# A change to a kernel

A Trainium2 kernel in raw Bass. Each change is traced through the code before it is run; then its result is given, and at the end why.

## The inputs

From the reference program:

~~~python
D_MODEL = 2048
BATCH = 1
SEQ = 256
DEPTH = 2
D_FOURIER = D_MODEL // 2
FOURIER_GROUPS = 8
FOURIER_GROUP_DIM = D_FOURIER // FOURIER_GROUPS
V_HEAD_DIM = 128
D_ATTN = D_MODEL // 2
N_HEADS = D_ATTN // V_HEAD_DIM
QK_NOPE_DIM = 128
QK_ROPE_DIM = 64
QK_HEAD_DIM = QK_NOPE_DIM + QK_ROPE_DIM
Q_LORA_RANK = D_MODEL // 4
KV_LORA_RANK = D_MODEL // 8
D_MIX = D_FOURIER + D_ATTN
IN_SPLITS = (D_FOURIER, D_FOURIER, Q_LORA_RANK, KV_LORA_RANK, QK_ROPE_DIM, D_ATTN)
D_IN = sum(IN_SPLITS)
ROPE_THETA = 10000.0
Q_BLOCK = 128
NORM_EPS = 1e-6
DEEPNORM_ALPHA = (2 * DEPTH) ** 0.25
DEEPNORM_BETA = (8 * DEPTH) ** -0.25
EPS = 1e-6
POOL_WINDOWS = (2, 4, 8, 16)
POOL_GROUPS = len(POOL_WINDOWS)
POOL_WIDTH = D_MODEL // 2
POOL_GC = POOL_WIDTH // POOL_GROUPS
DSA_HEADS = 16
DSA_HEAD_DIM = 64
DSA_WIDTH = DSA_HEADS * DSA_HEAD_DIM
IDX_HEADS = 16
IDX_DIM = 64
DSA_MAX_TOPK = 256
SWA_Q_HEADS = 32
SWA_KV_HEADS = 4
SWA_HEAD_DIM = 64
SWA_WIDTH = SWA_Q_HEADS * SWA_HEAD_DIM
def setup_inputs(seed=0):
    out = dict(first_inputs(seed))
    for name, value in second_inputs(seed + 1).items():
        if name != "x":
            out[name + "_2"] = value
    return out
def setup_inputs(seed=0):
    import zlib
    import numpy as np
    out = dict(_drawn_inputs(seed))
    spreads = {}
    factors = {'b_ada': 4.751,
     'q_norm': 8.0,
     'w_q_b': 3.031,
     'kv_norm': 8.0,
     'even_norm_2': 3.85,
     'even_pool_scale_2': 8.0,
     'even_q_gain_2': 8.0,
     'even_k_gain_2': 8.0,
     'odd_norm_2': 8.0,
     'odd_q_gain_2': 8.0,
     'odd_k_gain_2': 8.0,
     'odd_sinks_2': 34.63}
    for name, (base, spread) in spreads.items():
        noise = np.random.default_rng([zlib.crc32(name.encode()), seed]).standard_normal(out[name].shape)
        drawn = base * np.exp(spread * noise) if base else spread * noise
        out[name] = jnp.asarray(drawn.astype(out[name].dtype))
    for name, factor in factors.items():
        out[name] = (out[name] * factor).astype(out[name].dtype)
    return out
~~~

## The kernel

This version passes the check below. Parts that the changes do not touch are left out, as marked.

~~~python
import math
from collections import Counter
from contextlib import ExitStack
import numpy as np
import concourse.bass as bass
from concourse import mybir
F32 = mybir.dt.float32
F32R = mybir.dt.float32r
I32 = mybir.dt.int32
ALU = mybir.AluOpType
ACT = mybir.ActivationFunctionType
AX = mybir.AxisListType
D = 2048
S = 256
KT = D // 128
EPS = 1e-6
# ... lines 17 to 20 left out
SC = 1.0 / math.sqrt(192.0)
NSTG = 5
NSPLIT = 4
AHEAD = 3
# ... lines 25 to 33 left out
PLACE = dict(qn=16, kvn=24, ps=28, en=36, on=52, even_q_gain_2=68, even_k_gain_2=69, odd_q_gain_2=70, odd_k_gain_2=71)
NV = 72
class Free:
    def __init__(self, bufs):
        self.free = [(b, ()) for b in bufs]
    def get(self):
        return self.free.pop(0)
    def put(self, b, *signals):
        self.free.append((b, signals))
class Plan:
    def __init__(self):
# ... lines 45 to 47 left out
        self.jobs = []
        self.banks = Free([0, 1])
        self.pairs = Free([0, 1, 2])
        self.tmps = Free([0, 1])
        self.his = Free(range(NSPLIT))
        self.los = Free(range(NSPLIT))
        self.stgs = Free(range(NSTG))
        self.accs = Free([0, 1])
        self.pbuf = Free([0, 1, 2])
        self.ptbuf = Free([0, 1])
        self.rbuf = Free([0, 1, 2, 3])
        self.pt2buf = Free([0, 1, 2, 3])
# ... lines 60 to 74 stand in the diff
        return (name, self.count[name])
    def step(self, kind, **s):
        self.order.append((kind, s))
        return s
    def small(self, n):
        if self.sm_at + n > 512:
            self.sm_at = 0
        self.sm_at += n
        return self.sm_at - n
# ... lines 84 to 104 left out
    def now(self, bufs):
        while not bufs.free:
            self.round()
        return bufs.get()
# ... lines 109 to 114 left out
    def prep(self, job):
# ... lines 116 to 120 left out
        if job["mode"] == "split":
            hi, hfree = self.his.get()
            lo, lfree = self.los.get()
            job["hi"], job["lo"] = hi, lo
            a, b = self.tick("hi"), self.tick("lo")
            self.step("split", slot=slot, n=job["n"], hi=hi, lo=lo, ld=ld, hfree=hfree, lfree=lfree, hi_done=a)
            self.stgs.put(slot, b)
            job["split"] = b
        elif job["mode"] == "ada":
            job["dve"](job)
# ... lines 131 to 140 stand in the diff
                    j["mm"](j)
                if j.get("post"):
                    j["post"]()
                if j["mode"] != "ada":
                    self.round()
                    self.round()
    def group(self, cols, units, post, pre=None, late=None):
        g = {}
        n = sum(c[2] for c in cols)
        for q in range(8):
            src, at = [], 0
            for (w, c0, m) in cols:
                src.append((at, m, w, 2 * q, c0))
                at += m
            def body(job, q=q):
                if q == 0:
# ... lines 157 to 163 stand in the diff
                self.mm_last = tok
            def done():
                free = post(g["pair"], g["mm"])
                if callable(free):
                    self.later = lambda: self.pair_put(g["pair"], *free())
                else:
                    self.pair_put(g["pair"], *free)
            self.jobs.append(dict(mode="split", src=src, n=n, mm=body, pre=pre if q == 0 else late if q == 3 else None,
                                  post=done if q == 7 else None))
    def direct(self, nk, src, units, base, post, Tk, pre=None):
        g = {}
        nq = nk // 2
        for q in range(nq):
            def body(job, q=q):
# ... lines 178 to 181 left out
                self.step("direct", q=q, nk=nk, pair=g["pair"], free=free, ld=job["ld"], lat=Tk["lat"], slot=job["slot"],
                          units=units, base=base)
# ... lines 184 to 188 left out
            self.jobs.append(dict(mode="raw", src=src(q), n=src(q)[0][1], mm=body, pre=pre if q == 0 else None,
                                  post=done if q == nq - 1 else None))
    def ada(self, l, c0, n):
        st, out = {}, []
        per = 1024 // n
        for q in range(KT // per):
# ... lines 195 to 204 left out
            def fin():
# ... lines 206 to 208 left out
                if c0 < 2 * D:
# ... lines 210 to 212 left out
                    self.step("ada_col", bank=b, free=fr, n=n, per=per, a=st["a"], acc=acc, mm=mm, f=f, o=48 * l + f,
                              add=c0 >= D, mod_free=self.mod_free)
# ... lines 215 to 217 left out
                else:
                    for g in range(n // 512):
                        b, fr = self.now(self.banks)
                        mm, u = self.tick("ada_mm"), self.tick("gate_row")
                        gg = c0 // 512 + g - 8
                        self.step("ada_row", bank=b, free=fr, n=n, per=per, a=st["a"], acc=acc, mm=mm, g=g, gg=gg,
                                  r=48 * l + f + 4 * g, gate_free=self.gate_free[gg])
                        self.gate[gg] = u
                        self.banks.put(b, u)
                self.accs.put(st["a"], mm)
# ... lines 228 to 274 stand in the diff
                self.y_split(range(6), mm)
                return lambda: gate(pair, mm)
            return gate(pair, mm)
        def gate(pair, mm):
            free = []
            for j in range(2):
                b0 = blocks[2 * j]
                self.drain(lambda: self.z[b0] is not None and self.z[b0 + 1] is not None)
                i, ifree = self.now(self.tmps)
# ... lines 284 to 290 left out
    def y_split(self, qs, last):
        c = None
        for q in qs:
            hh, c = self.tick("h_hi"), self.tick("h_lo")
# ... lines 295 to 302 left out
        self.z_free = c
        for k in range(KT):
            self.z[k] = None
    def out_post(self, l, g):
        def post(pair, mm):
            free = []
            for t in range(2):
# ... lines 310 to 312 left out
                if l < 2:
                    i, ifree = self.now(self.tmps)
                    x, st = self.tick("out_x"), self.tick("out_stat")
# ... lines 316 to 319 left out
                elif l == 2:
                    i, ifree = self.now(self.tmps)
                    sq = self.tick("sumsq")
# ... lines 323 to 328 left out
            return free
        return post
    def w_out(self, l, w):
        for g in range(4):
            def late(g=g):
# ... lines 334 to 340 stand in the diff
        w = f"w_in{l}"
        Tk, arf = {}, []
        def begin():
            arf.extend(self.ar)
            Tk["fm"] = self.tick("fm_landed", 16)
            self.step("mla_begin", l=l, free=tuple(arf))
        def raw_post(first, n):
            def post(pair, mm):
# ... lines 349 to 362 left out
        def rope(dst, x, name):
# ... lines 364 to 369 left out
            i, ifree = yield from self.take(self.tmps)
# ... lines 371 to 375 left out
        def latents():
# ... lines 377 to 386 left out
            i, ifree = yield from self.take(self.tmps)
# ... lines 388 to 403 left out
        def u_post(j):
            def post(pair, mm):
# ... lines 406 to 412 left out
        def fourier(g):
# ... lines 414 to 417 left out
            i, ifree = yield from self.take(self.pbuf)
# ... lines 419 to 531 left out
        mm = self.tick("sm_mm")
        self.step("sm_mm", layer=kind, h=h, banks=[b0, b1], free=[f0, f1], q=qtok, k=ktok)
        yield
        L, nm, nmx, ss, es, ex, d = ([None, None] for _ in range(7))
# ... lines 536 to 551 left out
        for _ in range(SLACK):
# ... lines 553 to 567 left out
        mm = self.tick("sv_mm")
# ... lines 569 to 578 left out
        mm = None
# ... lines 580 to 602 left out
    def k_norm(self, parts, sq, raw, gq, gk, Tk, second=False):
# ... lines 604 to 744 left out
    def odd(self):
# ... lines 746 to 767 left out
        def q_post(j):
            def post(pair, mm):
# ... lines 770 to 788 left out
    def interleave(self, n0, extra, n1, some):
        body = self.jobs[n0:]
        del self.jobs[n0:]
        out, e = [], 0
        for i, j in enumerate(body):
            due = some * (i + 1) / n1 if i < n1 else some + (len(extra) - some) * (i + 1 - n1) / (len(body) - n1)
            while e < len(extra) and e < due:
                out.append(extra[e])
                e += 1
# ... lines 798 to 810 stand in the diff
        self.banks.put(0, ("ca", 1))
# ... lines 812 to 818 stand in the diff
            for i, j in enumerate(held):
                self.jobs.append(j)
                self.jobs.extend(more[i * 16 // 6:(i + 1) * 16 // 6])
            if not held:
                self.jobs.extend(more)
# ... lines 824 to 830 stand in the diff
                    self.zw = self.h[KT - 1]
            first[2 * q]["pre"] = pre0
            held = [first[8 * g + 2 * q + i] for g in range(3) for i in range(2)]
        def setup_bias():
            b, fr = self.banks.get()
            self.step("bias", bank=b, free=fr)
# ... lines 837 to 848 left out
        n0 = len(self.jobs)
        self.jobs.extend(rest)
        self.w_out(0, "w_out0")
        ex = []
        for c0 in (2 * D, 2 * D + 1024):
            ex += self.ada(0, c0, 1024)
# ... lines 855 to 883 stand in the diff
        return self
def unit(kind, bk, off, c0, n=128, t=0):
    return dict(kind=kind, bk=bk, off=off, c0=c0, n=n, t=t)
A4 = [unit("A", j // 2, (j % 2) * S, j * 128) for j in range(4)]
B2 = [unit("B", t, 0, 0, 512, t) for t in range(2)]
UQ = [unit("A", 0, 0, 0), unit("A", 0, S, 128), unit("A", 1, 0, 256)]
# ... lines 890 to 893 left out
    def wait_ge(self, signal):
        if signal is None:
            return
        name, v = signal
        if self.passed.get(name, 0) < v:
            self.passed[name] = v
            self.eng.wait_ge(SEM[name], v)
    def wait_all(self, signals):
        for s in signals:
            self.wait_ge(s)
SEM = {}
def build(nc, A):
    with ExitStack() as ctx:
        def sb(name, shape, dt=F32):
            return ctx.enter_context(nc.sbuf_tensor(name, shape, dt))
# ... lines 909 to 919 left out
        X = sb("X", [128, 2, D])
        Hh = sb("Hh", [128, KT, S], F32R)
        Hl = sb("Hl", [128, KT, S], F32R)
        Z = sb("Z", [128, KT, S])
        GT = sb("GT", [128, D])
        AC = sb("AC", [128, D])
        TMP = [sb(f"TMP{i}", [128, 512]) for i in range(2)]
# ... lines 927 to 939 left out
        VEC = sb("VEC", [128, 80])
# ... lines 941 to 943 left out
        MOD = sb("MOD", [128, 32])
        IB = sb("IB", [128, 3])
        INVF, BLK = IB[:, 0:1], IB[:, 1:3]
        STA = sb("STA", [128, 2, 4, 6])
# ... lines 948 to 950 left out
        SS2 = sb("SS2", [128, 8])
        PM = [ctx.enter_context(nc.psum_tensor(f"PM{i}", [128, 512], F32)) for i in range(4)]
# ... lines 953 to 956 left out
        XN = Z[:, :, :].rearrange("p k s -> p (k s)").rearrange("p (t n) -> p t n", t=2)
# ... lines 958 to 963 left out
        def ar(o, n):
            return AR[:, o:o + n]
        def sm(o, n):
            return SM[:, o:o + n]
        def bcast(ap, n):
            return bass.AP(ap.tensor, ap.offset, [list(ap.ap[0]), [0, n]])
        def two(t):
            return t.rearrange("p (t n) -> p t n", t=2)
# ... lines 972 to 995 left out
        const, vec, rope_tab = ("const_landed", 144), ("vec", 1), ("rope_tab", 2)
# ... lines 997 to 1017 left out
        def gpsimd(e):
            q = Queue(e)
            e.dma_start(BRW[:, :], A["b_ada"].rearrange("l (b p) -> (l b) p", p=128)).then_inc(SEM["brw_landed"], 16)
# ... lines 1021 to 1035 left out
            e.dma_start(AR[0:1, 512:768].bitcast(I32), A["positions"]).then_inc(SEM["pos_landed"], 16)
            e.dma_start(AR[0:32, 384:416], A["rel_bias_2"]).then_inc(SEM["rel_landed"], 16)
            e.dma_start(SNK[:, :], bass.AP(A["odd_sinks_2"].tensor, 0, [[0, 128], [1, 32]])).then_inc(SEM["rel_landed"], 16)
# ... lines 1039 to 1041 left out
            for kind, s in plan.order:
# ... lines 1043 to 1045 left out
                elif kind == "mla_begin":
                    q.wait_all(s["free"])
                    e.dma_start(ar(FM, 1024).rearrange("p (g d) -> p g d", g=8),
                                A["w_fmix"][s["l"]].rearrange("g c d -> c g d")).then_inc(SEM["fm_landed"], 16)
                elif kind == "ln_load":
                    q.wait_ge(s["scores"])
                    for o, v in ((0, A["ln_g"]), (D, A["ln_b"])):
                        src = bass.AP(v.tensor, s["l"] * D, [[0, 128], [1, D]])
                        e.dma_start(ar(o, D), src).then_inc(SEM["ln_landed"], 16)
                elif kind == "even_begin":
# ... lines 1056 to 1058 left out
                    e.dma_start(GT[:, :].rearrange("p (g n) -> p g n", g=8),
                                A["even_pool_w_2"][0].rearrange("g (c p) d -> p (g c) d", p=128)).then_inc(SEM["pw_landed"], 16)
                    q.wait_ge(("scr_landed", 16))
                    toeplitz(ar(T0, 4096), 0, 16)
                elif kind == "odd_begin":
# ... lines 1064 to 1069 left out
                    for h in range(32):
# ... lines 1071 to 1073 left out
                        e.tensor_tensor(t, t, ar(WM, 256), ALU.add).then_inc(SEM["toep_masked"], 1)
                elif kind == "out" and s["l"] == 3:
                    t, cs = s["t"], slice(s["g"] * 512, (s["g"] + 1) * 512)
                    q.wait_ge(s["done"])
                    e.dma_start(A["out"][0, t * 128:(t + 1) * 128, cs], X[:, t, cs]).then_inc(SEM["out_landed"], 16)
        def tensor(e):
# ... lines 1080 to 1082 left out
            def mm(out, l, r, start, stop):
                return e.matmul(out, l, r, start=start, stop=stop, skip_group_check=True)
            for kind, s in plan.order:
                if "bank" in s and kind != "setup":
                    B = PB[s["bank"]]
                if kind == "mm":
                    q.wait_all(s["free"])
# ... lines 1090 to 1096 stand in the diff
                        for u in s["units"]:
                            b = PM[2 * s["pair"] + u["bk"]]
                            first = k == 0 and u["bk"] not in opened
                            opened.add(u["bk"])
                            wh, wl = (W[:, kk, u["c0"]:u["c0"] + u["n"]] for W in (H, L))
                            if u["kind"] == "A":
# ... lines 1103 to 1106 left out
                            else:
                                out = b[:, u["off"]:u["off"] + u["n"]]
                                tk = slice(u["t"] * 128, u["t"] * 128 + 128)
# ... lines 1110 to 1113 left out
                elif kind == "direct":
# ... lines 1115 to 1117 left out
                    W = stg[s["slot"]]
                    ins = None
                    for kk in range(2):
                        k = 2 * s["q"] + kk
                        opened = set()
                        for u in s["units"]:
                            b = PM[2 * s["pair"] + u["bk"]]
                            first = k == 0 and u["bk"] not in opened
# ... lines 1126 to 1135 left out
                elif kind == "ada_col":
# ... lines 1137 to 1139 left out
                    nb, per = s["n"] // 128, s["per"]
# ... lines 1141 to 1211 left out
                elif kind == "fc_mm":
                    q.wait_ge(s["fs"])
                    q.wait_all(s["free"])
                    T = pbuf(s["buf"])
# ... lines 1216 to 1242 left out
                elif kind == "pt_mm":
                    q.wait_ge(s["d"])
                    q.wait_all(s["free"])
                    P = pbuf(s["buf"])
# ... lines 1247 to 1296 left out
                elif kind == "qsum":
# ... lines 1298 to 1300 left out
                    k, nb = s["k"], s["nb"]
# ... lines 1302 to 1332 left out
                elif kind == "kn_sum":
                    q.wait_ge(s["sq"])
# ... lines 1335 to 1348 left out
        def scalar(e):
            q = Queue(e)
            q.wait_ge(("c_mm", 1))
            e.activation(CA[:, :], PB[0][:, 0:16], ACT.Tanh, scale=0.5).then_inc(SEM["c_tanh"], 1)
            def act(out, x, f=ACT.Copy, **k):
                return e.activation(out, x, f, **k)
            for kind, s in plan.order:
                if "bank" in s and kind != "setup":
                    B = PB[s["bank"]]
                if "pair" in s:
                    P0, P1 = PM[2 * s["pair"]], PM[2 * s["pair"] + 1]
                if kind == "split":
# ... lines 1361 to 1363 left out
                    act(whi[s["hi"]][:, :, 0:n], stg[s["slot"]][:, :, 0:n]).then_inc(SEM["hi"], 1)
# ... lines 1365 to 1373 left out
                elif kind == "trans":
                    if s["q"] % 2:
                        q.wait_ge(s["mm"])
                        q.wait_all(s["tfree"])
                        q.wait_all(s["need"])
                        for kk in range(2):
                            k = 2 * s["q"] + kk
                            out, pin = TMP[s["tmp"]][:, kk * S:(kk + 1) * S], B[:, kk * S:(kk + 1) * S]
                            if s["how"] == "mod":
                                ins = act(out, pin, ACT.Identity, bias=MOD[:, k:k + 1], scale=MOD[:, 16 + k:17 + k])
                            else:
                                q.wait_ge(vec)
# ... lines 1386 to 1411 stand in the diff
                    act(TMP[s["tmp"]][:, :], (P0, P1)[s["j"]][:, :], ACT.Tanh, scale=0.5).then_inc(SEM["gate_tanh"], 1)
                elif kind == "y_split":
                    sl = slice(2 * s["q"], 2 * s["q"] + 2)
                    q.wait_all(s["y"])
                    q.wait_ge(s["last"])
                    act(Hh[:, sl, :], Z[:, sl, :]).then_inc(SEM["h_hi"], 1)
                elif kind == "out" and s["l"] == 2:
# ... lines 1419 to 1421 left out
                    act(TMP[s["tmp"]][:, :], X[:, t, g * 512:(g + 1) * 512], ACT.Square,
                        accum_out=SS2[:, 4 * t + g:4 * t + g + 1]).then_inc(SEM["sumsq"], 1)
                elif kind == "raw_out":
                    q.wait_ge(s["raw"])
                    act(ar(SQ + s["o"], S), ar(RAW + s["o"], S), ACT.Square).then_inc(SEM["raw_sq"], 1)
# ... lines 1427 to 1444 left out
                elif kind == "fw":
                    q.wait_ge(s["mm"])
                    q.wait_ge(s["zw"])
# ... lines 1448 to 1461 left out
                elif kind == "exp":
                    q.wait_ge(s["nmx"])
                    q.wait_all(s["bfree"])
                    for t in range(2):
                        ins = act(pbuf(s["buf"])[:, t * S:(t + 1) * S], B[:, t * S:(t + 1) * S], ACT.Exp,
                                  bias=sm(s["nm"] + t, 1), scale=SC, accum_out=sm(s["ss"] + t, 1))
# ... lines 1468 to 1472 left out
                elif kind == "av":
                    q.wait_ge(s["mm"])
                    q.wait_ge(s["zw"])
                    act(Z[:, 8 + s["h"], :], B[:, 0:S]).then_inc(SEM["av"], 1)
                elif kind == "sm_exp":
                    q.wait_ge(s["nmx"])
                    L = rbuf(s["buf"])
# ... lines 1480 to 1485 left out
                elif kind == "smt":
                    q.wait_ge(s["mm"])
                    q.wait_all(s["bfree"])
                    act(pt2(s["layer"], s["buf"]), B[:, 0:384]).then_inc(SEM["smt"], 1)
                elif kind == "sv":
                    q.wait_ge(s["mm"])
                    q.wait_ge(s["zw"])
                    act(Z[:, s["zb"], :], B[:, 0:S]).then_inc(SEM["sv"], 1)
                elif kind == "qsq":
                    q.wait_ge(s["q"])
                    q.wait_all(s["bfree"])
                    act(ar(SQ2 + s["buf"] * 512, S), ar(s["src"], S), ACT.Square).then_inc(SEM["qsq"], 1)
# ... lines 1498 to 1536 left out
        def vector(e):
            q = Queue(e)
            own = [0]
            def seen(ins):
                own[0] += 1
                ins.then_inc(SEM["ve"], 1)
                return ("ve", own[0])
            def stt(out, in0, scalar, in1, op0, op1):
                return e.scalar_tensor_tensor(out=out, in0=in0, scalar=scalar, in1=in1, op0=op0, op1=op1)
            def rsqrt(v, y, t, ready, last="ve"):
                q.wait_ge(ready)
                a = seen(e.tensor_scalar(y.bitcast(I32), v.bitcast(I32), -0.5, 1597463007.0, ALU.mult, ALU.add))
                for i in range(3):
                    q.wait_ge(a)
                    a = seen(e.tensor_tensor(t, y, y, ALU.mult))
                    q.wait_ge(a)
                    a = seen(stt(t, t, -0.5, v, ALU.mult, ALU.mult))
                    q.wait_ge(a)
                    ins = stt(y, t, 1.5, y, ALU.add, ALU.mult)
                    if i == 2 and last != "ve":
                        ins.then_inc(SEM[last], 1)
                        return None
                    a = seen(ins)
                return a
# ... lines 1561 to 1564 left out
            def setup(s):
                b1, b2, b3 = (PB[b] for b in s["bank"])
                q.wait_ge(("set_mm", 1))
                e.tensor_copy(VEC[:, 0:NV], b1[:, 0:NV]).then_inc(SEM["vec"], 1)
# ... lines 1569 to 1592 left out
            def meanvar(s, last, ready):
                mv, v = sm(s["mv"], 4), sm(s["v"], 2)
                q.wait_ge(ready)
                for t in range(2):
                    a = seen(e.bn_aggr(mv[:, 2 * t:2 * t + 2], STA[:, t, :, :]))
                q.wait_ge(a)
                a = seen(e.tensor_scalar(v, mv[:, 1::2], EPS, None, ALU.add))
                return rsqrt(v, sm(s["y"], 2), sm(s["t"], 2), a, last)
            for kind, s in plan.order:
                if "bank" in s and kind != "setup":
                    B = PB[s["bank"]]
                if "pair" in s:
                    P0, P1 = PM[2 * s["pair"]], PM[2 * s["pair"] + 1]
                if kind == "split":
# ... lines 1607 to 1610 left out
                    e.tensor_tensor(wlo[s["lo"]][:, :, 0:n], stg[s["slot"]][:, :, 0:n], whi[s["hi"]][:, :, 0:n].bitcast(F32),
                                    ALU.subtract).then_inc(SEM["lo"], 1)
# ... lines 1613 to 1624 left out
                elif kind == "ada_col":
                    nb, f, o = s["n"] // 128, s["f"], s["o"]
                    dst = MOD[:, f:f + nb]
                    q.wait_ge(s["mm"])
                    q.wait_ge(("bias", 1))
                    q.wait_ge(s["mod_free"])
                    ins = e.tensor_tensor(dst, B[:, 0:nb], BCL[:, o:o + nb], ALU.add)
                    if s["add"]:
                        q.wait_ge(seen(ins))
                        ins = e.tensor_scalar(dst, dst, 1.0, None, ALU.add)
                    ins.then_inc(SEM["mod"], 1)
                elif kind == "bias":
                    q.wait_ge(("bias_mm", 1))
                    e.tensor_copy(BCL[:, :], B[:, 0:96]).then_inc(SEM["bias"], 1)
                elif kind == "setup":
                    setup(s)
                elif kind == "trans":
                    T = TMP[s["tmp"]]
                    if s["q"] % 2 == 0:
                        q.wait_ge(s["mm"])
                        q.wait_all(s["tfree"])
                        q.wait_all(s["need"])
                        for kk in range(2):
                            k = 2 * s["q"] + kk
                            out, pin = T[:, kk * S:(kk + 1) * S], B[:, kk * S:(kk + 1) * S]
                            if s["how"] == "mod":
                                ins = e.tensor_scalar(out, pin, MOD[:, 16 + k:17 + k], MOD[:, k:k + 1], ALU.mult, ALU.add)
                            else:
                                q.wait_ge(vec)
                                o = PLACE[s["how"]] + k
                                ins = e.tensor_scalar(out, pin, VEC[:, o:o + 1], None, ALU.mult)
                        ins.then_inc(SEM["tr_even"], 1)
                    sl = slice(2 * s["q"], 2 * s["q"] + 2)
                    q.wait_ge(s["hh"])
                    q.wait_ge(s["aff"])
# ... lines 1660 to 1686 stand in the diff
                    q.wait_ge(s["ln"])
                    for t in range(2):
# ... lines 1689 to 1695 stand in the diff
                    q.wait_ge(s["th"])
                    stt(T[:, :], T[:, :], 1.0, pb[:, :], ALU.add, ALU.mult).then_inc(SEM["gate_in"], 1)
                    q.wait_ge(s["pr"])
                    q.wait_all(s["z"])
                    stt(zz, T[:, :], 0.5, zz, ALU.mult, ALU.mult).then_inc(SEM["gate_y"], 1)
                elif kind == "y_split":
                    sl = slice(2 * s["q"], 2 * s["q"] + 2)
                    q.wait_ge(s["hh"])
                    q.wait_ge(s["last"])
                    q.wait_all(s["y"])
                    e.tensor_tensor(Hl[:, sl, :], Z[:, sl, :], Hh[:, sl, :].bitcast(F32), ALU.subtract).then_inc(SEM["h_lo"], 1)
                elif kind == "out":
# ... lines 1708 to 1710 left out
                    if s["l"] < 2:
                        T = TMP[s["tmp"]]
# ... lines 1713 to 1717 left out
                        stt(x, x, ALPHA, T[:, :], ALU.mult, ALU.add).then_inc(SEM["out_x"], 1)
                        q.wait_ge(s["sum"])
                        e.bn_stats(STA[:, t, g, :], x).then_inc(SEM["out_stat"], 1)
                    else:
                        e.tensor_tensor(x, pb[:, :], x, ALU.add).then_inc(SEM["out_in"], 1)
# ... lines 1723 to 1727 left out
                elif kind == "rope":
# ... lines 1729 to 1736 left out
                    e.tensor_tensor(dst, dst, T[:, 0:S], ALU.add).then_inc(SEM["rope"], 1)
# ... lines 1738 to 1749 left out
                        ins = e.tensor_scalar(TMP[s["tmp"]][:, c * 128:(c + 1) * 128], IDN[:, :], y[:, c:c + 1], None, ALU.mult)
                    ins.then_inc(SEM["lat_diag"], 1)
                elif kind == "lat":
                    q.wait_ge(s["mm"])
                    q.wait_ge(vec)
# ... lines 1755 to 1760 left out
                elif kind == "fw":
# ... lines 1762 to 1765 left out
                    e.tensor_tensor(Z[:, g, 1:128], Z[:, g, 1:128], B[:, 129:256], ALU.add).then_inc(SEM["fw_z"], 1)
# ... lines 1767 to 1781 left out
                    e.tensor_scalar(sm(s["nm"], 2), sm(s["m"], 2), -SC, None, ALU.mult).then_inc(SEM["score_max"], 1)
                elif kind == "prob":
                    P = pbuf(s["buf"])
# ... lines 1785 to 1852 left out
                        ins = e.tensor_scalar(TMP[s["tmp"]][:, c * 128:(c + 1) * 128], IDN[:, :], y[:, c:c + 1], None, ALU.mult)
# ... lines 1854 to 1994 left out
~~~

## The check

Each version is built for the chip and then run in the instruction-level simulator with its race detector on. The run must end, and the outputs must be finite and agree with the reference within bounds. A version can fail by a data race, a semaphore race, a deadlock, NaN or inf, wrong values, a read of memory that it has not written, or a refusal by the build. The simulator fills memory that was never written with NaN and refuses most reads of bytes that still belong to an earlier tile.

## Change 1, to the kernel above

~~~diff
--- before.py
+++ after.py
@@ -60,15 +60,18 @@
         self.sqbuf = Free([0, 1])
         self.sm_at = 0
         self.h = [None] * KT
+        self.h_hi = [None] * KT
         self.z = [None] * KT
         self.y = [None] * KT
         self.x = {}
+        self.xn = [None] * 4
+        self.norm = None
         self.mod = {}
         self.gate = [None] * 4
         self.gate_free = [None] * 4
         self.h_free = self.z_free = self.zw = self.mod_free = None
         self.ar = ()
-        self.mm_last = self.ln = self.later = self.pool_mm = self.toep = None
+        self.mm_last = self.ln_in = self.later = self.pool_mm = self.toep = None
         self.ss = None
     def tick(self, name, by=1):
         self.count[name] += by
@@ -131,10 +134,12 @@
     def run(self):
         n = len(self.jobs)
         for i in range(n + AHEAD):
+            j = self.jobs[i - AHEAD] if i >= AHEAD else {}
+            if j.get("first"):
+                j["first"]()
             if i < n:
                 self.prep(self.jobs[i])
             if i >= AHEAD:
-                j = self.jobs[i - AHEAD]
                 if j.get("pre"):
                     j["pre"]()
                 if j.get("mm"):
@@ -157,7 +162,8 @@
                     g["pair"], g["free"] = self.pairs.get()
                 tok = self.tick("mm")
                 self.step("mm", q=q, pair=g["pair"], free=g["free"] if q == 0 else (), split=job["split"],
-                          hi=job["hi"], lo=job["lo"], units=units, h=[self.h[2 * q], self.h[2 * q + 1]])
+                          hi=job["hi"], lo=job["lo"], units=units, h=[self.h[2 * q], self.h[2 * q + 1]],
+                          h_hi=[self.h_hi[2 * q], self.h_hi[2 * q + 1]] if job.get("fresh") else None)
                 self.his.put(job["hi"], tok)
                 self.los.put(job["lo"], tok)
                 g["mm"] = tok
@@ -228,47 +234,49 @@
             src = (0, n, f"w_ada{l}", per * q, c0)
             out.append(dict(mode="ada", src=[src], n=n, dve=body, post=fin if q == KT // per - 1 else None))
         return out
-    def transposed(self, how, l, toks, qs=range(8)):
+    def transposed(self, how, l, qs):
         for q in qs:
+            toks = self.xn[q // 2]
             b, fr = self.now(self.banks)
             mm = self.tick("tr_mm")
             i, ifree = self.now(self.tmps)
             a, hh, c = self.tick("tr_even" if q % 2 == 0 else "tr_odd"), self.tick("h_hi"), self.tick("h_lo")
+            self.h_hi[2 * q] = self.h_hi[2 * q + 1] = hh
             need = [t for k in (2 * q, 2 * q + 1) for t in (self.mod[l, 4 + k // 4], self.mod[l, k // 4])] if how == "mod" else []
             self.step("trans", q=q, how=how, bank=b, free=fr, src=toks, mm=mm, tmp=i, tfree=ifree, need=need, aff=a,
                       hh=hh, h_free=self.h_free)
-            self.banks.put(b, a)
+            self.banks.put(b, *((a, hh) if q == 0 else (a,)))
             self.h[2 * q] = self.h[2 * q + 1] = c
             self.tmps.put(i, c)
-    def ln_to_h(self, x):
-        d, a = self.tick("xn0"), self.tick("xn1")
-        self.step("ln", x=x, mv=self.small(4), v=self.small(2), y=self.small(2), t=self.small(2), nb=self.small(1), nbt=self.tick("nb"),
-                  z_free=self.z_free)
-        return [d, a]
-    def mod_h(self, l, toks, qs=range(8)):
-        self.transposed("mod", l, toks, qs)
-        self.mod_free = self.h[KT - 1]
-    def rms_to_h(self, sst, ss, name):
-        yt = self.tick("rms_y")
-        d, a = self.tick("xn0"), self.tick("xn1")
-        self.step("rms", sst=sst, ss=ss, v=self.small(2), y=self.small(2), t=self.small(2), yt=yt, z_free=self.z_free)
-        self.transposed(name, None, [d, a])
+    def ln(self, x, post=None):
+        s = dict(mv=self.small(4), v=self.small(2), y=self.small(2), nb=self.small(1), t=self.small(2), nbt=self.tick("nb"))
+        self.step("ln", x=x, post=post, **s)
+        self.norm = dict(how="ln", ready=s["nbt"], y=s["y"], mv=s["mv"], nb=s["nb"], nm=post["nm"] if post else None)
+    def rms(self, sst, ss, nss):
+        y, yt = self.small(2), self.tick("rms_y")
+        self.step("rms", sst=sst, ss=ss, nss=nss, v=self.small(2), y=y, t=self.small(2), yt=yt)
+        self.norm = dict(how="rms", ready=yt, y=y)
+    def normed(self, cs):
+        for c in cs:
+            self.step("xn", c=c, z_free=self.z_free, **self.norm)
+            self.xn[c] = [self.tick("xn0"), self.tick("xn1")]
+    def mod_h(self, l, qs):
+        self.transposed("mod", l, qs)
+        self.mod_free = self.h[2 * qs[-1]]
     def post_norm(self, l):
-        s = dict(l=l, ln=self.ln, x=self.x[1, 3], mv=self.small(4), v=self.small(2), y=self.small(2), t=self.small(2), tmp=[])
-        ss = self.small(8) if l == 1 else None
-        tk = [self.tick("post_norm"), self.tick("post_norm")]
-        sq = None
-        if l == 1:
-            for t in range(2):
-                for g in range(4):
-                    i, ifree = self.now(self.tmps)
-                    sq = self.tick("sumsq")
-                    s["tmp"].append((i, ifree))
-                    self.tmps.put(i, sq)
-        self.step("post_norm", ss=ss, out=tk, **s)
-        self.ar = (tk[1],)
+        tk = [self.tick("post_norm") for _ in range(4)]
+        s = dict(l=l, ln=self.ln_in, x=self.x[1, 3], mv=self.small(4), v=self.small(2), y=self.small(2), t=self.small(2),
+                 z_free=self.z_free, out=tk)
+        if l == 0:
+            s.update(sum=self.small(1), nm=self.small(1), sq=self.small(1))
+            s["summed"], s["mean"], s["squared"] = self.tick("pn_sum"), self.tick("pn_mean"), self.tick("pn_sq")
+        else:
+            s["ss"] = self.small(4)
+            for _ in range(4):
+                s["squared"] = self.tick("sumsq")
+        self.ar = (tk[3],)
         self.h_free = self.mm_last
-        return tk, ss, sq
+        return self.step("post_norm", **s)
     def gate_post(self, blocks):
         def post(pair, mm):
             if blocks[-1] == KT - 1:
@@ -334,7 +342,7 @@
                 if g == 0:
                     self.y_rest()
                     if l < 2:
-                        self.ln = self.tick("ln_landed", 32)
+                        self.ln_in = self.tick("ln_landed", 32)
                         self.step("ln_load", l=l, scores=("score_mm", self.count["score_mm"]))
             self.group([(w, g * 512, 512)], B2, self.out_post(l, g), late=late)
     def mla(self, l):
@@ -798,13 +806,25 @@
             out.append(j)
         out += extra[e:]
         self.jobs.extend(out)
-    def lead(self, pre, layer):
+    def lead(self, first, trans, layer):
         n = len(self.jobs)
         begin = layer()
-        def both():
-            pre()
+        def lead():
+            first()
+            self.normed((0, 1))
+            trans((0, 1, 2))
             begin()
-        self.jobs[n]["pre"] = both
+        def more(q):
+            if q < 3:
+                self.normed((q + 1,))
+            trans((q + 2,))
+            if q == 5:
+                self.zw = self.h[KT - 1]
+        self.jobs[n]["first"] = lead
+        for q in range(8):
+            self.jobs[n + q]["fresh"] = True
+        for q in range(1, 6):
+            self.jobs[n + q]["pre"] = lambda q=q: more(q)
         return n
     def whole(self):
         self.banks.get()
@@ -812,7 +832,8 @@
         begin0 = self.mla(0)
         first, rest = self.jobs[0:24], self.jobs[24:]
         del self.jobs[:]
-        tk0 = self.ln_to_h(("x_landed", 32))
+        self.ln(("x_landed", 32))
+        self.normed(range(4))
         held = []
         for q in range(5):
             more = self.ada(0, q * 512, 512) + self.ada(0, D + q * 512, 512) if q < 4 else []
@@ -824,7 +845,7 @@
             if q == 4:
                 break
             def pre0(q=q):
-                self.mod_h(0, tk0, (2 * q, 2 * q + 1))
+                self.mod_h(0, (2 * q, 2 * q + 1))
                 if q == 0:
                     begin0()
                 if q == 3:
@@ -855,29 +876,25 @@
         for c0 in (0, 1024, D, D + 1024):
             ex += self.ada(1, c0, 1024)
         self.interleave(n0, ex, 52, 74)
-        def pre1():
-            tk, _, _ = self.post_norm(0)
-            t2 = self.ln_to_h(tk[1])
-            self.mod_h(1, t2)
-            self.zw = self.h[KT - 1]
-        n1 = self.lead(pre1, lambda: self.mla(1))
+        def norm1():
+            p = self.post_norm(0)
+            self.ln(p["out"][3], p)
+        n1 = self.lead(norm1, lambda qs: self.mod_h(1, qs), lambda: self.mla(1))
         self.w_out(1, "w_out1")
         ex = []
         for c0 in (2 * D, 2 * D + 1024):
             ex += self.ada(1, c0, 1024)
-        self.interleave(n1 + 4, ex, 72, 32)
-        def pre2():
-            tk, ss, st = self.post_norm(1)
-            self.rms_to_h(st, ss, "en")
-            self.zw = self.h[KT - 1]
-        self.lead(pre2, self.even)
+        self.interleave(n1 + 6, ex, 70, 32)
+        def norm2():
+            p = self.post_norm(1)
+            self.rms(p["squared"], p["ss"], 4)
+        self.lead(norm2, lambda qs: self.transposed("en", None, qs), self.even)
         self.w_out(2, "even_w_out")
-        def pre3():
+        def norm3():
             self.ar = (self.mm_last,)
             self.h_free = self.mm_last
-            self.rms_to_h(self.x[1, 3], None, "on")
-            self.zw = self.h[KT - 1]
-        self.lead(pre3, self.odd)
+            self.rms(self.x[1, 3], None, 8)
+        self.lead(norm3, lambda qs: self.transposed("on", None, qs), self.odd)
         self.w_out(3, "odd_w_out")
         self.run()
         self.drain()
@@ -1090,7 +1107,31 @@
                     q.wait_ge(s["split"])
                     H, L = whi[s["hi"]], wlo[s["lo"]]
                     ins = None
-                    for kk in range(2):
+                    for kk in range(2) if s["h_hi"] else ():
+                        k = 2 * s["q"] + kk
+                        q.wait_ge(s["h_hi"][kk])
+                        opened = set()
+                        for u in s["units"]:
+                            b = PM[2 * s["pair"] + u["bk"]]
+                            first = k == 0 and u["bk"] not in opened
+                            opened.add(u["bk"])
+                            for W in (H, L):
+                                w = W[:, kk, u["c0"]:u["c0"] + u["n"]]
+                                if u["kind"] == "A":
+                                    mm(b[0:u["n"], u["off"]:u["off"] + S], w, Hh[:, k, :], first and W is H, False)
+                                else:
+                                    tk = slice(u["t"] * 128, u["t"] * 128 + 128)
+                                    mm(b[:, u["off"]:u["off"] + u["n"]], Hh[:, k, tk], w, first and W is H, False)
+                        q.wait_ge(s["h"][kk])
+                        for u in s["units"]:
+                            b = PM[2 * s["pair"] + u["bk"]]
+                            w = H[:, kk, u["c0"]:u["c0"] + u["n"]]
+                            if u["kind"] == "A":
+                                ins = mm(b[0:u["n"], u["off"]:u["off"] + S], w, Hl[:, k, :], False, k == KT - 1)
+                            else:
+                                tk = slice(u["t"] * 128, u["t"] * 128 + 128)
+                                ins = mm(b[:, u["off"]:u["off"] + u["n"]], Hl[:, k, tk], w, False, k == KT - 1)
+                    for kk in () if s["h_hi"] else range(2):
                         k = 2 * s["q"] + kk
                         q.wait_ge(s["h"][kk])
                         opened = set()
@@ -1386,26 +1427,46 @@
                                 o = PLACE[s["how"]] + k
                                 ins = act(out, pin, scale=VEC[:, o:o + 1])
                         ins.then_inc(SEM["tr_odd"], 1)
-                    q.wait_ge(s["aff"])
-                    q.wait_ge(s["h_free"])
-                    act(Hh[:, 2 * s["q"]:2 * s["q"] + 2, :], two(TMP[s["tmp"]][:, :])).then_inc(SEM["h_hi"], 1)
-                elif kind == "ln":
-                    q.wait_ge(s["nbt"])
+                    if s["q"] == 0:
+                        q.wait_ge(s["mm"])
+                        q.wait_all(s["need"])
+                        q.wait_ge(s["h_free"])
+                        for k in range(2):
+                            pin = B[:, k * S:(k + 1) * S]
+                            if s["how"] == "mod":
+                                ins = act(Hh[:, k, :], pin, ACT.Identity, bias=MOD[:, k:k + 1], scale=MOD[:, 16 + k:17 + k])
+                            else:
+                                q.wait_ge(vec)
+                                o = PLACE[s["how"]] + k
+                                ins = act(Hh[:, k, :], pin, scale=VEC[:, o:o + 1])
+                        ins.then_inc(SEM["h_hi"], 1)
+                    else:
+                        q.wait_ge(s["aff"])
+                        q.wait_ge(s["h_free"])
+                        act(Hh[:, 2 * s["q"]:2 * s["q"] + 2, :], two(TMP[s["tmp"]][:, :])).then_inc(SEM["h_hi"], 1)
+                elif kind == "xn":
+                    cols = slice(512 * s["c"], 512 * s["c"] + 512)
+                    q.wait_ge(s["ready"])
                     q.wait_ge(s["z_free"])
-                    y = s["y"] + 1
-                    act(XN[:, 1, :], X[:, 1, :], ACT.Identity, bias=sm(s["nb"], 1), scale=sm(y, 1)).then_inc(SEM["xn1"], 1)
-                elif kind == "rms":
-                    q.wait_ge(s["yt"])
+                    if s["how"] == "ln":
+                        ins = act(XN[:, 1, cols], X[:, 1, cols], ACT.Identity, bias=sm(s["nb"], 1), scale=sm(s["y"] + 1, 1))
+                    else:
+                        ins = act(XN[:, 1, cols], X[:, 1, cols], scale=sm(s["y"] + 1, 1))
+                    ins.then_inc(SEM["xn1"], 1)
+                elif kind == "post_norm" and s["l"] == 0:
                     q.wait_ge(s["z_free"])
-                    act(XN[:, 1, :], X[:, 1, :], scale=sm(s["y"] + 1, 1)).then_inc(SEM["xn1"], 1)
-                elif kind == "post_norm" and s["l"] == 1:
-                    for t in range(2):
-                        q.wait_ge(s["out"][t])
-                        for g in range(4):
-                            i, ifree = s["tmp"][4 * t + g]
-                            q.wait_all(ifree)
-                            act(TMP[i][:, :], X[:, t, g * 512:(g + 1) * 512], ACT.Square,
-                                accum_out=sm(s["ss"] + 4 * t + g, 1)).then_inc(SEM["sumsq"], 1)
+                    q.wait_ge(s["out"][1])
+                    act(XN[:, 0, :], X[:, 0, :], accum_out=sm(s["sum"], 1)).then_inc(SEM["pn_sum"], 1)
+                    q.wait_ge(s["summed"])
+                    act(sm(s["nm"], 1), sm(s["sum"], 1), scale=-1.0 / D).then_inc(SEM["pn_mean"], 1)
+                    q.wait_ge(s["mean"])
+                    act(XN[:, 0, :], X[:, 0, :], ACT.Square, bias=sm(s["nm"], 1), accum_out=sm(s["sq"], 1)).then_inc(SEM["pn_sq"], 1)
+                elif kind == "post_norm":
+                    q.wait_ge(s["z_free"])
+                    for n in range(4):
+                        t, cols = n // 2, slice(1024 * (n % 2), 1024 * (n % 2) + 1024)
+                        q.wait_ge(s["out"][n])
+                        act(XN[:, t, cols], X[:, t, cols], ACT.Square, accum_out=sm(s["ss"] + n, 1)).then_inc(SEM["sumsq"], 1)
                 elif kind == "gate":
                     q.wait_ge(s["mm"])
                     q.wait_all(s["tfree"])
@@ -1660,27 +1721,44 @@
                     q.wait_ge(s["h_free"])
                     e.tensor_tensor(Hl[:, sl, :], two(T[:, :]), Hh[:, sl, :].bitcast(F32), ALU.subtract).then_inc(SEM["h_lo"], 1)
                 elif kind == "ln":
+                    mv, v, y = sm(s["mv"], 4), sm(s["v"], 2), sm(s["y"], 2)
                     q.wait_ge(s["x"])
-                    for t in range(2):
+                    for t in (1,) if s["post"] else (0, 1):
                         for g in range(4):
                             a = seen(e.bn_stats(STA[:, t, g, :], X[:, t, g * 512:(g + 1) * 512]))
-                    a = meanvar(s, "ve", a)
-                    mv, y = sm(s["mv"], 4), sm(s["y"], 2)
+                    if s["post"]:
+                        p = s["post"]
+                        q.wait_ge(a)
+                        a = seen(e.bn_aggr(mv[:, 2:4], STA[:, 1, :, :]))
+                        q.wait_ge(p["squared"])
+                        seen(e.tensor_scalar(v[:, 0:1], sm(p["sq"], 1), 1.0 / D, EPS, ALU.mult, ALU.add))
+                        q.wait_ge(a)
+                        a = seen(e.tensor_scalar(v[:, 1:2], mv[:, 3:4], EPS, None, ALU.add))
+                        a = rsqrt(v, y, sm(s["t"], 2), a)
+                    else:
+                        a = meanvar(s, "ve", a)
                     q.wait_ge(a)
                     stt(sm(s["nb"], 1), mv[:, 2:3], -1.0, y[:, 1:2], ALU.mult, ALU.mult).then_inc(SEM["nb"], 1)
-                    q.wait_ge(s["z_free"])
-                    e.tensor_scalar(XN[:, 0, :], X[:, 0, :], mv[:, 0:1], y[:, 0:1], ALU.subtract, ALU.mult).then_inc(SEM["xn0"], 1)
                 elif kind == "rms":
                     v, y = sm(s["v"], 2), sm(s["y"], 2)
-                    ss = SS2[:, :] if s["ss"] is None else sm(s["ss"], 8)
+                    ss = SS2[:, :] if s["ss"] is None else sm(s["ss"], s["nss"])
                     q.wait_ge(s["sst"])
                     a = seen(e.tensor_reduce(v, two(ss), AX.X, ALU.add))
                     q.wait_ge(a)
                     a = seen(e.tensor_scalar(v, v, 1.0 / D, EPS, ALU.mult, ALU.add))
                     rsqrt(v, y, sm(s["t"], 2), a, "rms_y")
-                    q.wait_ge(s["yt"])
+                elif kind == "xn":
+                    cols = slice(512 * s["c"], 512 * s["c"] + 512)
+                    out, x, y = XN[:, 0, cols], X[:, 0, cols], sm(s["y"], 1)
+                    q.wait_ge(s["ready"])
                     q.wait_ge(s["z_free"])
-                    e.tensor_scalar(XN[:, 0, :], X[:, 0, :], y[:, 0:1], None, ALU.mult).then_inc(SEM["xn0"], 1)
+                    if s["how"] == "rms":
+                        ins = e.tensor_scalar(out, x, y, None, ALU.mult)
+                    elif s["nm"] is None:
+                        ins = e.tensor_scalar(out, x, sm(s["mv"], 1), y, ALU.subtract, ALU.mult)
+                    else:
+                        ins = e.tensor_scalar(out, x, sm(s["nm"], 1), y, ALU.add, ALU.mult)
+                    ins.then_inc(SEM["xn0"], 1)
                 elif kind == "post_norm":
                     a = meanvar(s, "ve", s["x"])
                     mv, y = sm(s["mv"], 4), sm(s["y"], 2)
@@ -1689,7 +1767,9 @@
                         q.wait_ge(a)
                         b = seen(stt(X[:, t, :], X[:, t, :], mv[:, 2 * t:2 * t + 1], ar(0, D), ALU.subtract, ALU.mult))
                         q.wait_ge(b)
-                        stt(X[:, t, :], X[:, t, :], y[:, t:t + 1], ar(D, D), ALU.mult, ALU.add).then_inc(SEM["post_norm"], 1)
+                        for o in (0, 1024):
+                            x = X[:, t, o:o + 1024]
+                            stt(x, x, y[:, t:t + 1], ar(D + o, 1024), ALU.mult, ALU.add).then_inc(SEM["post_norm"], 1)
                 elif kind == "gate":
                     pb, T, b0 = (P0, P1)[s["j"]], TMP[s["tmp"]], s["b0"]
                     zz = Z[:, b0:b0 + 2, :].rearrange("p k n -> p (k n)")
~~~

### Trace

1. Hunks in order.
   - Plan state: adds `h_hi`, `xn`, `norm`; renames `ln` state to `ln_in`.
   - `run`: calls `j["first"]()` before `prep`.
   - `group`: the mm step gains `h_hi` for "fresh" jobs.
   - `transposed`: reads `self.xn[q // 2]`, records `h_hi`, and frees bank q 0 with `(a, hh)`.
   - `ln`, `rms`, `normed`, `mod_h`, `post_norm`: statistics are split from normalisation. There are four 512-column chunks and four `post_norm` ticks, with new semaphores `pn_sum`, `pn_mean`, `pn_sq`.
   - `lead`: transposes 0 to 2 come first, and 3 to 7 are spread over jobs 1 to 5.
   - `whole`: uses the new calls; the interleave starts at `n1 + 6`.
   - Tensor: Hh products are issued before Hl products.
   - Scalar: trans q 0 reads PSUM directly; adds `xn` chunks and `post_norm` sums into XN.
   - Vector: `ln` takes one half's variance from Scalar; adds `xn` chunks and half-width `post_norm`.

2. Chunk mapping. Transpose q covers columns 256q to 256q+255, and chunk c covers 512c to 512c+511, so `q // 2` is right. At the lead, `normed((0, 1))` serves q 0, 1, 2. Job 1 makes chunk 2 and transposes 3 (chunk 1). Job 2 makes chunk 3 and transposes 4 (chunk 2). Job 5 transposes 7 (chunk 3). Job q needs `self.h[2 * q]`; by its body, transposes through q+2 exist. Jobs 6 and 7 find 6 and 7 ready. No token is stale.

3. Does interleaving break the lead? `interleave(n1 + 6, ...)` leaves jobs 0 to 5 adjacent. Jobs 6 and 7 may have ada jobs among them but keep their dicts, including `fresh`. The overwritten `pre` on jobs 1 to 5 would matter only if the first group had a `late` at q 3; the layers' first `group` calls are left out.

4. Lead ordering. `first` runs at the start of the iteration whose mm job is job n, after every w_out mm and post. `self.h_free = self.mm_last` is therefore the last w_out product, and `self.x[1, 3]` exists. Three jobs were already prepared, and the fourth is prepared after the norm. Its split sits behind the norm on both queues and needs nothing from a later mm. Tensor gets transposes 0 to 2, then mm 0. No cycle appears.

5. `post_norm` for l 0. Vector increments `post_norm` four times: (t0,0), (t0,1024), (t1,0), (t1,1024). Scalar waits `out[1]`, which covers all of X[:,0,:], and `z_free` before writing XN, which aliases Z. It then sums into `sum` (`pn_sum`), forms `nm = -sum/D` after waiting `summed`, and squares x+nm after waiting `mean`. Each accumulator read has a semaphore before it, as the DRAIN warning in the Trainium skill's VectorE page requires for this pattern. The second XN write is after the first by the same waits.

6. Vector `ln` with `post`. It waits `out[3]`, runs bn_stats on half 1, aggregates into `mv[:, 2:4]`, waits `p["squared"]`, and writes v0 = sq/D + EPS without keeping its token. Is v0 visible to `rsqrt`? The following write of v1 returns a later `ve` count, which needs v0's increment too, and `rsqrt` waits on it. `nb` uses mv[2] and y[1]. In `xn`, half 0 computes (x + nm)·y0 with nm negative, so the sign is right. Nothing reads mv[0:2] on this path, so their being unwritten is harmless.

7. XN scratch against XN result. Vector's `xn` write of XN[:,0,cols] waits `ready` = `nb`, issued after `pn_sq` was waited. For l 1, `rms_y` follows `sst`, the fourth `sumsq`. Both engines' XN writes follow the scratch writes. Sums: index n has t = n//2, `ss` is four wide, and `two(ss)` with n 2 reduces to two values. The odd layer passes `None` and uses SS2, eight wide. These agree.

8. Z reuse. `self.zw` is now set at q 5, after transpose 7. The first group's post is at q 7, so its Z writers take the new value. Whether `begin()` starts a task that captures `zw` earlier is in omitted lines.

9. `mod_free`. It is now h[2*qs[-1]], an h_lo token. In layer 0 the pair (2q, 2q+1) gives h of block 2(2q+1), already recorded. A later `ada_col` waits on Vector's own earlier h_lo, so no cycle forms. Layer 1's MOD writes come after q 3's pre, with the token of transpose 7.

10. Fresh mm. `q.wait_ge(s["h_hi"][kk])` precedes the Hh products, and `q.wait_ge(s["h"][kk])` precedes the Hl products. Trip k 0 with A4: bank 0's unit 0 starts with H; L accumulates; unit 1 at offset 256 has start False and overwrites because the bits are clear, then its L and Hl add. Middle trip k 7: no start. Last k 15: stop is on Hl only. Sums are the same three products. `h_hi` is incremented by Scalar alone, in plan order.

11. Trans q 0, Scalar side. It waits `mm`, `need`, `h_free` and writes Hh from B. TMP is not touched, so no `tfree` is needed. Vector writes T from the same B, waits `hh` and `aff`, and forms Hl = T − Hh. The two engines' rounding differences fall into Hl, so the sum stays T. Bank release carries both `a` and `hh`, so the next writer is ordered after both readers.

12. Are the two readers of B ordered with each other? Vector waits `s["mm"]` then reads B; Scalar waits `s["mm"]` then reads B. Neither waits for the other. They are on all 128 partitions of one bank. The Trainium skill's PSUM page says that different engines reading one bank × quadrant together also raise PSUM_COLLISION, so this is a genuine chip hazard, reached at the first transpose of every layer. As a memory race there is no writer between them, and both are after the transpose. Whether the simulator's detector counts two reads is not settled by the printed code.

13. Small storage and semaphores. Scratch slots are a 512-column ring; y, nb and nm must live until chunk 3 at job 2, and only a few slots are taken meanwhile in visible code. The creation of the three new semaphores is in omitted lines; `tick` counts them under the same names that are incremented.

14. Weighing. Dataflow, accumulation flags, XN aliasing and releases all close. The riskiest new access is Scalar's direct read of bank B at q 0; against overwriting it is closed by `self.banks.put(b, *((a, hh) if q == 0 ...))`, and its overlap with Vector's read is the one open exposure, to a bank conflict. With no write involved, the forecast leans to a pass.

Verdict before the run: it passes the check (chance of passing: 69 in 100).

### Result

The version failed with a data race.

~~~text
PsumBankConflict: PSUM bank conflict (core 0): Activation READ(PB1) and the earlier DVE READ(PB1) both use PSUM bank 5, partitions 0-31, and nothing orders them: the earlier instruction is DVE instruction #89 and engine Activation is only synchronized with DVE instructions through #87.
Prior Instruction I-4033 : DVE TensorScalarPtr wait:S[mod]>=2 out=[dt.float32@TMP0_set:[[512, 128], [1, 256]]] in=[dt.float32@PB1_set:[[512, 128], [1, 256]], dt.float32@MOD_set+16:[[32, 128], [1, 1]], dt.float32@MOD_set:[[32, 128], [1, 1]]] op0=AluOpType.mult reverse0=False op1=AluOpType.add reverse1=False apply_transpose=False is_tensor_scalar_addr=False is_scalar_tensor_tensor=False is_tensor_tensor_scan=False negate_second_output=False 
Current Instruction I-1536 : ACT Activation wait:S[mod]>=2 out=[dt.float32r@Hh_set:[[4096, 128], [1, 256]]] in=[dt.float32@PB1_set:[[512, 128], [1, 256]], dt.float32@MOD_set:[[32, 128], [1, 1]], dt.float32@MOD_set+16:[[32, 128], [1, 1]], 0] func=ActivationFunctionType.Identity 
~~~

## Trying a fix

Step 12 found it: at transpose 0 the DVE TensorScalarPtr (#89, PB1 to TMP0) and the new Activation (PB1 to Hh) both wait only for `mod` and their inputs; Activation is synchronized with DVE through #87. The bank's two readers need an order. Making Vector wait for `hh` keeps Scalar's direct read first.

~~~diff
--- before.py
+++ after.py
@@ -1703,4 +1703,6 @@
                     T = TMP[s["tmp"]]
                     if s["q"] % 2 == 0:
+                        if s["q"] == 0:
+                            q.wait_ge(s["hh"])
                         q.wait_ge(s["mm"])
                         q.wait_all(s["tfree"])
~~~

Vector now reads the bank of transpose 0 only after Scalar's two reads have raised `h_hi`. Scalar waits there for `mm`, `need` and `h_free`, none of which follows this Vector step, so no cycle forms. No count changes, and Vector already waited for `hh` later in the step. Other transposes have one PSUM reader each. The remaining risk is a fault hidden by this early stop, in the chunked XN writes over Z or the later leads. Chance of passing: 83 in 100.

The patched version passed the check.

The pass confirms that the unordered pair of reads was the only fault this check met; the patched version was not run on a chip. The patch cures it: Scalar's second read raises `h_hi` before Vector reads the bank. It gives up the overlap of the two reads at transpose 0 and keeps Scalar's direct read. The `hh` in the bank's release is now implied by `a` and could go.

## Why change 1 failed

By the Trainium skill's PSUM page, two engines may not use one bank and quadrant at once, reads against reads included.

Before the change, Scalar waited for `s["aff"]` and read TMP, so each transpose's bank had one reader: Vector at even `q`, Scalar at odd.

A chip would be harmed whenever the reads overlap: the page measured such pairs raising PSUM_COLLISION, mostly with wrong data.

The trace in hindsight. Step 12 held both the unordered pair and the rule that it breaks. It then fell back to "As a memory race there is no writer between them" and left the detector's view open. Step 14 turned that into "With no write involved, the forecast leans to a pass", assuming without support that the check needs a writer. The run shows that the check also requires an order between two reads.

Step 11 dealt with the next writer of the bank through `(a, hh)`, and that release orders nothing between the two readers. Step 14 rightly limited it to overwriting and named the overlap as the one open exposure; its error was the weight it gave that exposure.

To carry over. When a change gives a second engine a direct access to a PSUM bank and 32-partition quadrant that another engine already uses, look for an order between the two accesses, even when both are reads. A shared wait on the producer, and a release that carries both tokens, do not order them.
